# A change to a kernel

A Trainium2 kernel in Tile. Each change is traced through the code before it is run; then its result is given, and at the end why.

## The inputs

From the reference program:

~~~python
D_MODEL = 1024
BATCH = 1
SEQ = 512
DEPTH = 2
RET_HEADS = 4
RET_DK = 128
RET_DV = 128
FOX_HEADS = 8
FOX_DH = 64
D_FF = 2816
CHUNK = 128
Q_BLOCK = 128
ROPE_BASE = 10000.0
EPS = 1e-6
RET_QK = RET_HEADS * RET_DK
RET_V = RET_HEADS * RET_DV
FOX_W = FOX_HEADS * FOX_DH
IN_SPLITS = (RET_QK, RET_QK, RET_V, RET_V, FOX_W, FOX_W, FOX_W, FOX_HEADS, D_MODEL, D_MODEL)
IN_COLS = sum(IN_SPLITS)
BLOCK = 128
NORM_EPS = 1e-6
SWA_WINDOW = 128
SWA_HEADS = 4
SWA_KV_HEADS = 2
SWA_HEAD_DIM = 64
CONV_WIDTH = 256
CONV_K = 3
MLA_HEADS = 4
MLA_Q_RANK = 256
MLA_KV_RANK = 128
MLA_NOPE_DIM = 64
MLA_ROPE_DIM = 32
MLA_V_DIM = 64
ROPE_THETA = 10000.0
SB_HEADS = 4
SB_HEAD_DIM = 64
GROUP_WIDTH = 256
N_GROUPS = 4
D_MIX = GROUP_WIDTH * N_GROUPS
A_Q = SWA_HEADS * SWA_HEAD_DIM
A_KV = SWA_KV_HEADS * SWA_HEAD_DIM
SB_W = SB_HEADS * SB_HEAD_DIM
D_IN = int(sum(IN_SIZES))
SPLIT_IDX = [int(v) for v in np.cumsum(IN_SIZES)[:-1]]
_drawn_inputs = setup_inputs
def setup_inputs(seed=0):
    out = dict(first_inputs(seed))
    for name, value in second_inputs(seed + 1).items():
        if name != "x":
            out[name + "_2"] = value
    return out
def setup_inputs(seed=0):
    import zlib
    import numpy as np
    out = dict(_drawn_inputs(seed))
    spreads = {}
    factors = {'ret_norm': 3.362,
     'norm_ffn2': 2.733,
     'attn_sinks_2': 8.0,
     'conv_b_2': 8.0,
     'mla_q_norm_2': 5.922,
     'mla_kv_norm_2': 3.596}
    for name, (base, spread) in spreads.items():
        noise = np.random.default_rng([zlib.crc32(name.encode()), seed]).standard_normal(out[name].shape)
        drawn = base * np.exp(spread * noise) if base else spread * noise
        out[name] = __import__('jax').numpy.asarray(drawn.astype(out[name].dtype))
    for name, factor in factors.items():
        out[name] = (out[name] * factor).astype(out[name].dtype)
    return out
~~~

## The kernel

This version passes the check below. Parts that the changes do not touch are left out, as marked.

~~~python
from contextlib import ExitStack
from itertools import islice
import numpy as np
import concourse.bass as bass
import concourse.tile as tile
from concourse import mybir
from concourse._compat import with_exitstack
F32 = mybir.dt.float32
F32R = mybir.dt.float32r
I32 = mybir.dt.int32
AF = mybir.ActivationFunctionType
ALU = mybir.AluOpType
AX = mybir.AxisListType
PSUM = bass.MemoryType.PSUM
P = 128
S = 512
D = 1024
NK = 8
NF = 22
EPS = 1e-6
NEG = -1.0e30
SMALL = {}
def _small_layout():
    off = 0
    def add(name, n):
        nonlocal off
        SMALL[name] = (off, n)
        off += n
# ... lines 29 to 45 left out
N_SMALL = _small_layout()
CST = {"ident": (0, 128), "T": (128, 512), "caus": (640, 128), "swa": (768, 256),
       "sadd": (1024, 128), "tri": (1152, 128), "smul": (1280, 128), "negones": (1408, 128)}
N_CST = 1536
WC = 1056
HALVES = (slice(0, 256), slice(256, 512))
WB = 4
def weave(main, fill, ratio):
    acc = 0.0
    for _ in main:
        acc += ratio
        while acc >= 1.0:
            acc -= 1.0
            if next(fill, None) is None:
                acc = -1e9
    drain(fill)
def drain(gen):
    for _ in gen:
        pass
def ahead(gens):
    gens = [iter(g) for g in gens]
    for i, g in enumerate(gens):
        if i == 0:
            next(g)
            yield 1
        for n, _ in enumerate(g):
            if n == 3 and i + 1 < len(gens):
                next(gens[i + 1])
            yield 1
def chain(*gens):
    for g in gens:
        yield from g
class Order:
    def __init__(self, tc, engine):
        self.tc, self.engine, self.last = tc, engine, None
    def __enter__(self):
        self.start = len(self.tc.nc.cur_bb.bb.instructions)
    def __exit__(self, *exc):
        for i in self.tc.nc.cur_bb.bb.instructions[self.start:]:
            if i.engine == self.engine:
                if self.last is not None:
                    self.tc.add_manual_dep(i, self.last.name, mybir.DependencyInfo(mybir.DependencyClass.NoSync, mybir.DependencyReason.DATA),
                                           reason="order")
                self.last = i
        return False
class Net:
    def __init__(self, ctx, tc, a):
# ... lines 93 to 95 left out
        self.cp = en(tc.tile_pool(name="const", bufs=1))
        self.xp = en(tc.tile_pool(name="xp", bufs=1))
        self.xgp = en(tc.tile_pool(name="xgp", bufs=16))
        self.wr = en(tc.tile_pool(name="wr", bufs=3))
        self.wh = en(tc.tile_pool(name="wh", bufs=WB))
        self.wl = en(tc.tile_pool(name="wl", bufs=WB))
        self.tp = en(tc.tile_pool(name="tp", bufs=6))
        self.rp = en(tc.tile_pool(name="rp", bufs=1))
        self.sp = en(tc.tile_pool(name="sp", bufs=2))
        self.ps = en(tc.tile_pool(name="ps", bufs=4, space=PSUM))
        cp = self.cp
        self.small = cp.tile([P, N_SMALL], F32, name="small")
        nc.scalar.dma_start(out=self.small, in_=a["small"])
        self.x = [self.xp.tile([P, S], F32, name=f"x{k}", tag=f"x{k}") for k in range(NK)]
        self.onesf = cp.tile([P, P], F32, name="onesf")
        nc.vector.memset(self.onesf, 1.0)
        self.one = self.onesf[:, 0:1]
    def constants(self):
        nc, cp, a = self.nc, self.cp, self.a
        self.identf = cp.tile([P, P], F32, name="identf")
        nc.sync.dma_start(out=self.identf, in_=a["cst"][:, 0:128])
        self.smul = cp.tile([P, P], F32, name="smul")
        o = CST["smul"][0]
        nc.sync.dma_start(out=self.smul, in_=a["cst"][:, o:o + 128])
        self.r = {}
        for nm in ("ident", "T", "caus", "swa", "sadd", "tri", "negones"):
            o, n = CST[nm]
            raw = self.t(name="craw")
            nc.sync.dma_start(out=raw[:, :n], in_=a["cst"][:, o:o + n])
            t = cp.tile([P, n], F32R, name=f"r_{nm}")
            nc.scalar.copy(t, raw[:, :n])
            self.r[nm] = t
    def t(self, name="t"):
        return self.tp.tile([P, S], F32, tag="t", name=name)
    PS_BUFS = {"mm": 3, "s": 2, "tp": 2, "pv": 1}
    def pst(self, tag, name="ps"):
        return self.ps.tile([P, S], F32, tag=tag, bufs=self.PS_BUFS[tag], name=name)
    def mmps(self):
        return self.pst("mm", "mmps")
    def col(self, name, i):
        o, _ = SMALL[name]
        return self.small[:, o + i:o + i + 1]
    def cols(self, name):
        o, n = SMALL[name]
        return self.small[:, o:o + n]
    def weights(self, src, n=1024):
        nc = self.nc
        raw = self.wr.tile([P, WC], F32, tag="raw", name="wraw")
        nc.sync.dma_start(out=raw[:, :n], in_=src)
        m = n // 2
        halves = []
        for i in range(2):
            r = raw[:, i * m:i * m + m]
            hi = self.wh.tile([P, WC // 2], F32R, tag="hi", name="whi")[:, :m]
            nc.scalar.copy(hi, r)
            lo = self.wl.tile([P, WC // 2], F32R, tag="lo", name="wlo")[:, :m]
            nc.vector.tensor_tensor(out=lo, in0=r, in1=hi.bitcast(F32), op=ALU.subtract)
            halves.append((hi, lo))
        def get(c, w):
            hi, lo = halves[c // m]
            c %= m
            return hi[:, c:c + w], lo[:, c:c + w]
        return get
    def acc(self, out, items, start=True, stop=True):
        mm = self.nc.tensor.matmul
        n = len(items)
        for i, (lh, ll, rh, rl) in enumerate(items):
            mm(out, lhsT=lh, rhs=rh, start=start and i == 0, stop=False)
            mm(out, lhsT=lh, rhs=rl, start=False, stop=False)
            mm(out, lhsT=ll, rhs=rh, start=False, stop=stop and i == n - 1)
    def split(self, hi, lo, src):
        self.nc.scalar.copy(hi, src)
        self.nc.vector.tensor_tensor(out=lo, in0=src, in1=hi.bitcast(F32), op=ALU.subtract)
    def split_scaled(self, hi, lo, src, scale):
        self.nc.scalar.activation(hi, src, AF.Copy, scale=scale)
        self.nc.vector.scalar_tensor_tensor(out=lo, in0=src, scalar=scale, in1=hi.bitcast(F32),
                                            op0=ALU.mult, op1=ALU.subtract)
    def rsqrt(self, out, ms, n):
        nc = self.nc
        y = self.sp.tile([P, 16], F32, tag="ny", name="ny")[:, :n]
        b = self.sp.tile([P, 16], F32, tag="nb", name="nb")[:, :n]
# ... lines 177 to 179 left out
        nc.vector.tensor_tensor(out=b, in0=b, in1=ms, op=ALU.mult)
        p = self.sp.tile([P, 16], F32, tag="np", name="np")[:, :n]
        nc.vector.tensor_scalar(out=p, in0=b, scalar1=0.375, scalar2=-1.25, op0=ALU.mult, op1=ALU.add)
        nc.vector.tensor_tensor(out=p, in0=p, in1=b, op=ALU.mult)
        nc.vector.scalar_tensor_tensor(out=y, in0=p, scalar=1.875, in1=y, op0=ALU.add, op1=ALU.mult)
        nc.vector.tensor_tensor(out=b, in0=y, in1=y, op=ALU.mult)
        nc.vector.scalar_tensor_tensor(out=b, in0=b, scalar=-0.5, in1=ms, op0=ALU.mult, op1=ALU.mult)
        nc.vector.scalar_tensor_tensor(out=out, in0=b, scalar=1.5, in1=y, op0=ALU.add, op1=ALU.mult)
    def colsum(self, out, *sqs):
        for i, sq in enumerate(sqs):
            n = sq.shape[-1] // 128
            for j in range(n):
                self.nc.tensor.matmul(out[:, j:j + 1], lhsT=sq[:, 128 * j:128 * j + 128], rhs=self.one,
                                      start=i == 0 and j == 0, stop=i == len(sqs) - 1 and j == n - 1)
    def bcast(self, out_ps, r):
        for j in range(r.shape[-1]):
            self.nc.tensor.transpose(out_ps[:, 128 * j:128 * j + 128], r[:, j:j + 1].to_broadcast([P, P]), self.identf)
    def smallcol(self, tag, n=4):
        return self.sp.tile([P, n], F32, tag=tag, name=tag)
    def norm_begin(self):
        self.xg = []
        self.sq = None
        self.sq2 = None
    def norm_half(self, k, gain, c):
        nc = self.nc
        if c.start == 0:
            self.xg.append(tuple(self.xgp.tile([P, S], F32R, tag="xg", name=n) for n in ("xh", "xl")))
        hi, lo = self.xg[k]
        self.split_scaled(hi[:, c], lo[:, c], self.x[k][:, c], gain)
        if k == 0:
            nc.scalar.activation(self.sq[:, c], self.x[k][:, c], AF.Square)
        else:
            q = self.t("sq")[:, c]
            nc.scalar.activation(q, self.x[k][:, c], AF.Square)
            nc.gpsimd.tensor_tensor(out=self.sq[:, c], in0=self.sq[:, c], in1=q, op=ALU.add)
    def norm_tile(self, k, gain, second=None):
        hi = self.xgp.tile([P, S], F32R, tag="xg", name="xh")
        lo = self.xgp.tile([P, S], F32R, tag="xg", name="xl")
        self.split_scaled(hi, lo, self.x[k], gain)
        self.xg.append((hi, lo))
        self.sq = self.add_square(self.sq, self.x[k])
        if second is not None:
            self.sq2 = self.add_square(self.sq2, self.x[k], scale=second)
    def add_square(self, acc, src, scale=1.0):
        nc = self.nc
        if acc is None:
            acc = self.t("sqa")
            nc.scalar.activation(acc, src, AF.Square, scale=scale)
            return acc
        q = self.t("sq")
        nc.scalar.activation(q, src, AF.Square, scale=scale)
        nc.gpsimd.tensor_tensor(out=acc, in0=acc, in1=q, op=ALU.add)
        return acc
    def rs_from(self, sq, width, tag, times=None, cs=None):
        nc = self.nc
        if cs is None:
            cs = self.pst("tp", "cs")
        sqs = sq if isinstance(sq, list) else [sq]
        n = sqs[0].shape[-1] // 128
        self.colsum(cs, *sqs)
        ms = self.smallcol("ms")[:, :n]
        nc.vector.tensor_scalar(out=ms, in0=cs[:, 0:n], scalar1=1.0 / width, scalar2=EPS, op0=ALU.mult, op1=ALU.add)
        r = self.smallcol(tag)[:, :n]
        self.rsqrt(r, ms, n)
        if times is not None:
            nc.vector.tensor_scalar(out=r, in0=r, scalar1=times, scalar2=None, op0=ALU.mult)
        return r
    def bc_sbuf(self, r, tag="rsb", pool=None, tile_of=None, bank="pv"):
        b = self.pst(bank, "bc")
        self.bcast(b, r)
        t = tile_of() if tile_of else (pool or self.rp).tile([P, S], F32, tag=tag, name=tag)
        self.nc.scalar.copy(t, b)
        return t
    def norm_end(self):
        self.rs = self.rs_from(self.sq, D, "rs")
        self.rsb = self.bc_sbuf(self.rs)
    def items(self, w, xs, base=0):
        return [w(base + 128 * k, 128) + xs[k] for k in range(len(xs))]
    def proj(self, src, xs=None, w=None):
        w = w or self.weights(src)
        ps = self.mmps()
        self.acc(ps, self.items(w, xs or self.xg))
        return ps
    def ffn(self, w_in, w_out, next_gain, last=False, first=False):
        nc = self.nc
        with self.tc.tile_pool(name="ffn", bufs=1) as up:
            us = []
            w0 = None
            if first:
                self.norm_begin()
                for k in range(NK):
                    nc.sync.dma_start(out=self.x[k], in_=self.a["xT"][k])
                    if k == 0:
                        w0 = self.weights(w_in[0])
                for k in range(NK):
                    self.norm_tile(k, self.col("nf10", k))
            xg = self.xg
            for i in range(NF):
                pa = self.proj(w_in[2 * i], xg, w0 if i == 0 else None)
                pb = self.proj(w_in[2 * i + 1], xg)
                if i == 0:
                    if first:
# ... lines 282 to 287 left out
                t2 = self.t("t2")
                nc.vector.tensor_tensor(out=t2, in0=pb, in1=rsb, op=ALU.mult)
                nc.vector.tensor_tensor(out=t2, in0=t1, in1=t2, op=ALU.mult)
                hi = up.tile([P, S], F32R, tag="u", bufs=2 * NF, name="uh")
                lo = up.tile([P, S], F32R, tag="u", bufs=2 * NF, name="ul")
                self.split(hi, lo, t2)
                us.append((hi, lo))
            if last:
                self.norm2_begin()
            else:
                self.norm_begin()
            n = 0
            for m in range(8):
                ps = self.mmps()
                for k in range(NF):
                    if n % 8 == 0:
                        wt = self.weights(w_out[n // 8])
                    self.acc(ps, [wt(128 * (n % 8), 128) + us[k]], start=k == 0, stop=k == NF - 1)
                    n += 1
                nc.vector.scalar_tensor_tensor(out=self.x[m], in0=ps, scalar=0.5, in1=self.x[m], op0=ALU.mult, op1=ALU.add)
                if last:
                    self.norm_tile(m, self.gfp[:, m:m + 1], self.col("nfin", m))
                else:
                    self.norm_tile(m, next_gain(m))
    def scale_rows(self, t, r, on_act):
        if on_act:
            self.nc.scalar.activation(t, t, AF.Copy, scale=r)
        else:
            self.nc.vector.tensor_scalar(out=t, in0=t, scalar1=r, scalar2=None, op0=ALU.mult)
    def softmax(self, ps, t, scale, bias=None):
        nc = self.nc
        mx = self.sp.tile([P, 1], F32, tag="mx", bufs=4, name="mx")
        if bias is not None:
            nc.vector.tensor_tensor_reduce(out=t, in0=ps, in1=bias, scale=1.0, scalar=-3.0e38, op0=ALU.add, op1=ALU.max, accum_out=mx)
            src = t
        else:
            nc.vector.tensor_reduce(out=mx, in_=ps, axis=AX.X, op=ALU.max)
            src = ps
        sm = self.sp.tile([P, 1], F32, tag="sm", bufs=4, name="sm")
        nc.vector.tensor_scalar(out=mx, in0=mx, scalar1=-scale, scalar2=None, op0=ALU.mult)
        nc.scalar.activation(t, src, AF.Exp, bias=mx, scale=scale, accum_out=sm)
        nc.vector.reciprocal(out=sm, in_=sm)
        self.scale_rows(t, sm, bias is None)
    def causal_pair(self, q_of, k_of, v_of, scale, bias, prob, ptile, evac):
        nc = self.nc
        mm = nc.tensor.matmul
        T = {}
        def place(e, i):
            key, o = ((("a", e), 0), (("m",), 256 * e), (("a", e), 128), (("b", e), 0))[i]
            if key not in T:
                T[key] = prob()
            return T[key][:, o:o + 128 * (i + 1)]
        def logits(i):
            n = 128 * (i + 1)
            sc = [self.pst("s", "sc")[:, :n] for _ in range(2)]
            ops = []
            for e in range(2):
                (qh, ql), (kh, kl) = q_of(e, slice(128 * i, n)), k_of(e, n)
                ops.append([(qh, kh), (qh, kl), (ql, kh)])
            for s3 in range(3):
                for e in range(2):
                    mm(sc[e], lhsT=ops[e][s3][0], rhs=ops[e][s3][1], start=s3 == 0, stop=False)
            for e in range(2):
                mm(sc[e][:, n - 128:n], lhsT=self.r["ident"], rhs=self.r["caus"], start=False, stop=True)
            for e in range(2):
                self.softmax(sc[e], place(e, i), scale, None if bias is None else bias[e][:, :n])
        def bank(kb, half, pv):
            qs = [i for i in (2 * half, 2 * half + 1) if i >= kb]
            w = 128 * len(qs)
            tp = self.pst("tp", "ptp")[:, :2 * w]
            for e in range(2):
                for n, i in enumerate(qs):
# ... lines 360 to 376 left out
    def mix(self, l, next_gain):
        nc, a = self.nc, self.a
        xg = self.xg
        w = a["mix_w"][l]
        C = {"rq": 0, "rk": 4, "rg": 8, "fq": 12, "fk": 16, "gr": 20, "gf": 28}
        with self.tc.tile_pool(name="mix", bufs=1) as mp:
            BUFS = {"A": 10, "c": 2, "v": 8, "qk": 10, "pt": 8, "raw": 8, "gt": 4}
            def mt(tag, dt=F32R, name=None):
                return mp.tile([P, S], dt, tag=tag, bufs=BUFS[tag], name=name or tag)
            def tok(src, n, banks, tts):
                ws = [self.weights(src[c][:, :4 * n], 4 * n) for c in range(2)]
                for tt in tts:
                    for k in range(NK):
                        sl = slice(128 * tt, 128 * tt + 128)
                        self.acc(banks[tt], [(xg[k][0][:, sl], xg[k][1][:, sl]) + ws[k // 4](n * (k % 4), n)],
                                 start=k == 0, stop=k == NK - 1)
            def v_evac(res, banks, half, rs):
                for tt in range(4):
                    c = slice(256 * half, 256 * half + 256)
                    self.split_scaled(res[tt][0][:, c], res[tt][1][:, c], banks[tt][:, 0:256], rs[:, tt:tt + 1])
            def pair_banks():
                b = [self.mmps(), self.mmps()]
                return [b[tt // 2][:, 256 * (tt % 2):256 * (tt % 2) + 256] for tt in range(4)]
# ... lines 400 to 405 left out
            z = self.sp.tile([P, 4, 8], F32, tag="ffz", name="ffz")
            e = self.sp.tile([P, 4, 8], F32, tag="ffe", name="ffe")
# ... lines 408 to 423 left out
            T = self.r["T"]
# ... lines 425 to 437 left out
            rcs = self.sp.tile([P, 16], F32, tag="rcs", name="rcs")
# ... lines 439 to 480 left out
            def ret_gate(h):
                ps = self.proj(w[C["rg"] + h], xg)
                g = self.t("g")
                nc.vector.tensor_tensor(out=g, in0=ps, in1=rsb, op=ALU.mult)
                th = self.t("th")
                nc.scalar.activation(th, g, AF.Tanh, scale=0.5)
                nc.vector.scalar_tensor_tensor(out=g, in0=th, scalar=1.0, in1=g, op0=ALU.add, op1=ALU.mult)
                nc.vector.scalar_tensor_tensor(out=raw[h], in0=raw[h], scalar=self.col(f"rn{l}", h), in1=g, op0=ALU.mult, op1=ALU.mult)
                yield 1
            def ret_norm():
                rr = self.smallcol("rr", 16)
                self.rsqrt(rr, rcs, 16)
                nc.vector.tensor_scalar(out=rr, in0=rr, scalar1=0.5, scalar2=None, op0=ALU.mult)
                for h in range(4):
                    b = self.pst("tp", "rbc")
                    self.bcast(b, rr[:, 4 * h:4 * h + 4])
                    nc.vector.tensor_tensor(out=raw[h], in0=raw[h], in1=b, op=ALU.mult)
                yield 1
            fv = []
            def fv_proj(half):
                if not fv:
                    fv.extend((mt("v"), mt("v")) for _ in range(4))
                fb = pair_banks()
                tok(a["mix_v"][l][2 + half], 256, fb, range(4))
                yield 1
                v_evac(fv, fb, half, rs)
                yield 1
            fqk = {}
            def fox_proj(p):
                r2 = fqk[p] = []
                for nm in ("fq", "fk"):
                    ps = self.proj(w[C[nm] + p], xg)
                    t = self.t("fqk")
                    nc.vector.tensor_tensor(out=t, in0=ps, in1=rsb, op=ALU.mult)
                    hi, lo = mt("qk"), mt("qk")
                    self.split(hi, lo, t)
                    r2.append((hi, lo))
                    yield 1
            yt = {}
            def fox_attn(p):
# ... lines 521 to 532 left out
                def rows(e):
                    return slice(64 * e, 64 * e + 64)
                def evac(half, pv):
                    for e in range(2):
                        nc.scalar.copy(yt[p][rows(e), 256 * half:256 * half + 256], pv[rows(e), 256 * e:256 * e + 256])
# ... lines 538 to 542 left out
            gates = {}
            def gate(nm, m, tile_of):
                ps = self.proj(w[C[nm] + m], xg)
                g = tile_of()
                nc.vector.tensor_tensor(out=g, in0=ps, in1=rsb, op=ALU.mult)
                nc.scalar.activation(g, g, AF.Tanh, scale=0.5)
                gates[nm, m] = g
                yield 1
# ... lines 551 to 607 left out
    def trig(self, cos, sin, ang):
        nc = self.nc
        nc.scalar.activation(cos, ang, AF.Abs)
        nc.vector.tensor_scalar(out=cos, in0=cos, scalar1=-1.0, scalar2=float(np.pi / 2), op0=ALU.mult, op1=ALU.add)
        nc.scalar.activation(cos, cos, AF.Sin)
        nc.scalar.activation(sin, ang, AF.Sin)
    def rope_tables(self, hp):
        nc, a = self.nc, self.a
        frq = hp.tile([P, 18], F32, name="frq")
# ... lines 617 to 619 left out
        self.cosq = hp.tile([P, S], F32, name="cosq")
        self.sinq = hp.tile([P, S], F32, name="sinq")
# ... lines 622 to 624 left out
        self.reduce_angle(ang, lambda dt, n: self.tp.tile([P, S], dt, tag="t", name=n))
        self.trig(self.cosq, self.sinq, ang)
        nc.vector.tensor_scalar(out=self.sinq, in0=self.sinq, scalar1=frq[:, 17:18], scalar2=None, op0=ALU.mult)
        pc = hp.tile([P, 4], I32, name="pc")
        nc.sync.dma_start(out=pc, in_=a["posc"])
        pf = hp.tile([P, 4], F32, name="pf")
        nc.vector.tensor_copy(pf, pc)
        self.cosk = hp.tile([P, 4, 16], F32, name="cosk")
        self.sink = hp.tile([P, 4, 16], F32, name="sink")
        nc.vector.tensor_tensor(out=self.sink, in0=pf.unsqueeze(2).to_broadcast([P, 4, 16]),
                                in1=frq[:, 0:16].unsqueeze(1).to_broadcast([P, 4, 16]), op=ALU.mult)
        self.reduce_angle(self.sink, lambda dt, n: self.tp.tile([P, S], dt, tag="t", name=n)[:, :64].rearrange("p (j c) -> p j c", j=4))
        self.trig(self.cosk, self.sink, self.sink)
    def hybrid(self, l, hp, rbp, out):
        nc, a = self.nc, self.a
        xg = self.xg
        w = a["hyb_w"][l]
        ident = self.r["ident"]
        mm = nc.tensor.matmul
        C = {"cq": 0, "ckv": 2, "aq": 3, "ak": 5, "dq": 6, "dk": 8, "bb": 10, "bc": 12, "bx": 14, "gate": 16}
        BUFS = {"qk": 13, "v": 10, "y": 8, "pt": 4, "pr": 8}
        def ht(tag, dt=F32R, name=None):
            return hp.tile([P, S], dt, tag=tag, bufs=BUFS[tag], name=name or tag)
# ... lines 648 to 728 left out
        def gate(i):
            ps = self.proj(w[C["gate"] + i], xg)
            g = self.t("g")
            nc.vector.tensor_tensor(out=g, in0=ps, in1=rsb, op=ALU.mult)
            th = self.t("th")
            tanhs.append(nc.scalar.activation(th, g, AF.Tanh, scale=0.5))
            y[i] = ht("y", F32)
            nc.vector.scalar_tensor_tensor(out=y[i], in0=th, scalar=1.0, in1=g, op0=ALU.add, op1=ALU.mult)
            yield 1
        zs = {}
        def residual_norm():
            rs0b = self.bc_sbuf(rs0, "rsb2", rbp)
            yield 1
            for m in range(NK):
                self.tc.keep_in_program_order(nc.vector.scalar_tensor_tensor(
                    out=self.x[m], in0=self.x[m], scalar=self.col("nfin", m), in1=rs0b, op0=ALU.mult, op1=ALU.mult))
                yield 1
        def group(gi, ts, bank="tp"):
            sqs = []
            for t in ts:
                q = self.t("gsq")
                nc.scalar.activation(q, t, AF.Square)
                sqs.append(q)
            gated(gi, ts)
            b = self.pst(bank, "gbc")
            r = self.rs_from(sqs, 256, "gr", 0.5, b)
            yield 1
            self.bcast(b, r)
            for i in (2 * gi, 2 * gi + 1):
                nc.vector.tensor_tensor(out=y[i], in0=y[i], in1=b, op=ALU.mult)
            yield 1
        def gated(gi, ts):
            for i, t in enumerate(ts):
                i += 2 * gi
                nc.vector.scalar_tensor_tensor(out=y[i], in0=t, scalar=self.col(f"ngrp{l}", i), in1=y[i], op0=ALU.mult, op1=ALU.mult)
        def operand(gi, tag):
            for i in (2 * gi, 2 * gi + 1):
                zs[i] = ht(tag, F32R, "zh"), ht(tag, F32R, "zl")
                self.split(*zs[i], y[i])
            yield 1
        def scaled(src, scale):
            ps = self.proj(src, xg)
            t = self.t("pq")
            if scale == 1.0:
                nc.vector.tensor_tensor(out=t, in0=ps, in1=rsb, op=ALU.mult)
            else:
                nc.vector.scalar_tensor_tensor(out=t, in0=ps, scalar=scale, in1=rsb, op0=ALU.mult, op1=ALU.mult)
            hi, lo = ht("qk"), ht("qk")
            self.split(hi, lo, t)
            return hi, lo
# ... lines 779 to 783 left out
        def swa():
            ya = hp.tile([P, 2, S], F32, tag="dq0", bufs=1, name="ya")
            for i in range(4):
# ... lines 787 to 790 left out
                for g in range(2):
# ... lines 792 to 799 left out
                    mx = self.sp.tile([P, 2], F32, tag="amx", bufs=4, name="amx")
                    sm = self.sp.tile([P, 2], F32, tag="asm", bufs=4, name="asm")
                    es = self.sp.tile([P, 2], F32, tag="aes", bufs=4, name="aes")
# ... lines 803 to 860 left out
        def mla_rope():
            ps = self.mmps()
            self.acc(ps, [mla["uq"](384 * k + 256, 128) + cq[k] for k in range(2)])
            t, sw = self.t("mr"), self.t("msw")
            nc.vector.tensor_tensor(out=t, in0=ps, in1=rqb, op=ALU.mult)
            nc.vector.stream_shuffle(out=sw, in_=t, mask=swap)
            nc.vector.tensor_tensor(out=sw, in0=sw, in1=self.sinq, op=ALU.mult)
            nc.vector.tensor_tensor(out=t, in0=t, in1=self.cosq, op=ALU.mult)
            nc.vector.tensor_tensor(out=t, in0=t, in1=sw, op=ALU.add)
            mla["r"] = t
            yield 1
        def mla_query(p):
            ps = self.mmps()
            self.acc(ps, [mla["uq"](384 * k + 128 * p, 128) + cq[k] for k in range(2)])
            for e in range(2):
                h = 2 * p + e
                t = self.t("mq")
                nc.vector.tensor_tensor(out=t[0:64], in0=ps[64 * e:64 * e + 64], in1=rqb[64 * e:64 * e + 64], op=ALU.mult)
                nc.scalar.copy(t[64:96], mla["r"][32 * h:32 * h + 32])
                qh, ql = ht("qk"), ht("qk")
                self.split(qh[0:96], ql[0:96], t[0:96])
                mla["q", h] = qh, ql
            yield 1
        yc = []
        def mla_attn(p):
            yt = ht("v", F32, "yc")
            yc.append(yt)
            def rows(e):
                return slice(64 * e, 64 * e + 64)
            def evac(half, pv):
                for e in range(2):
                    nc.scalar.copy(yt[rows(e), 256 * half:256 * half + 256], pv[rows(e), 256 * e:256 * e + 256])
            def v_of(kb):
                c = 256 * (kb % 2) + 128 * p
                hi, lo = mla["v"][kb // 2]
                return hi[:, c:c + 128], lo[:, c:c + 128]
            yield from self.causal_pair(
                lambda e, q: tuple(v[0:96, q] for v in mla["q", 2 * p + e]),
                lambda e, n: tuple(v[0:96, :n] for v in mla["k", 2 * p + e]),
                v_of, 96.0 ** -0.5, None, lambda: ht("pr", F32), lambda: ht("pt"), evac)
        dqk = {}
        qpad = []
        def stick_pad():
            for i in range(2):
                v = hp.tile([P, 2, S], F32R, tag=f"dq{i}", bufs=1, name="dq")
                for e in range(2):
                    nc.gpsimd.memset(v[64 - 64 * e:128 - 64 * e, e].bitcast(F32), 0.0)
                qpad.append(v)
        def steps(src, evac):
            wt = self.weights(src)
            yield 1
            ps = self.mmps()
            for k in range(NK):
                self.acc(ps, [wt(128 * k, 128) + xg[k]], start=k == 0, stop=k == NK - 1)
                if k < NK - 1:
                    yield 1
            evac(ps)
            yield 1
        def stick_key(p):
            def evac(ps):
                t = self.t("pq")
                nc.vector.tensor_tensor(out=t, in0=ps, in1=rsb, op=ALU.mult)
                dqk["k", p] = ht("qk"), ht("qk")
                self.split(*dqk["k", p], t)
            return steps(w[C["dk"] + p], evac)
        def stick_query(p):
            def evac(ps):
                t = dqk["q", p] = self.t("pq")
                nc.vector.scalar_tensor_tensor(out=t, in0=ps, scalar=0.125, in1=rsb, op0=ALU.mult, op1=ALU.mult)
            return steps(w[C["dq"] + p], evac)
        def stick_pads(p):
            for e in range(2):
                bs = slice(64 * e, 64 * e + 64)
                self.split(qpad[0][bs, e], qpad[1][bs, e], dqk["q", p][bs])
            yield 1
        yd = [None, None]
        nl, zs_, pvs, hl = {}, {}, {}, {}
        def both(t, w):
            return t.rearrange("p (e c) -> p e c", e=2)[:, :, 256 - w:]
        def width(half, kb):
            return 128 * (2 * half + 2 - max(2 * half, kb))
        def stick_logits(u):
            p, half, kb = u
            w_ = width(half, kb)
            q0 = max(2 * half, kb)
            qs, ks = slice(128 * q0, 128 * q0 + w_), slice(128 * kb, 128 * kb + 128)
            z = zs_[u] = self.pst(("s", "tp")[len(zs_) % 2], "dz")
            z3 = both(z, w_)
            (qh, ql), (kh, kl) = qpad, dqk["k", p]
            for i, (lh, r) in enumerate(((kh, qh), (kh, ql), (kl, qh))):
                mm(z3, lhsT=lh[:, ks], rhs=r[:, :, qs], start=i == 0, stop=i == 2 and kb < 2 * half)
            if kb >= 2 * half:
                mm(z3[:, :, 0:128], lhsT=ident, rhs=self.r["sadd"].unsqueeze(1).to_broadcast([P, 2, P]), start=False, stop=True)
            t = hp.tile([P, S], F32, tag="lk", bufs=2, name="lk")
            t3 = both(t, w_)
            nc.scalar.activation(t3, z3, AF.Abs)
            table(nc.scalar.activation(t3, t3, AF.Exp, scale=-1.0))
            table(nc.scalar.activation(t3, t3, AF.Ln, bias=self.one))
            nc.vector.scalar_tensor_tensor(out=t3, in0=z3, scalar=0.0, in1=t3, op0=ALU.max, op1=ALU.add)
            nl[u] = ht("pr"), ht("pr")
            self.split(both(nl[u][0], w_), both(nl[u][1], w_), t3)
        def stick_probs(u):
# ... lines 963 to 966 left out
            top = kb == 2 * half + 1
            for i, v in enumerate(nl[u]):
                mm(z3, lhsT=self.r["tri"], rhs=both(v, w_), start=False, stop=top and i == 1, skip_group_check=True)
            for k2 in range(kb + 1, 2 * half + 2):
                w2 = width(half, k2)
                for i, v in enumerate(nl[p, half, k2]):
                    mm(both(z, w2), lhsT=self.r["negones"], rhs=both(v, w2), start=False, stop=k2 == 2 * half + 1 and i == 1,
                       skip_group_check=True)
            t = self.t("sa")
            t3 = both(t, w_)
            table(nc.scalar.activation(t3, z3, AF.Exp))
            hl[u] = both(ht("pt"), w_), both(ht("pt"), w_)
            self.split(*hl[u], t3)
        def stick_values(u):
            p, half, kb = u
            if yd[p] is None:
                yd[p] = ht("v", F32, "yd")
            c = 256 * (kb % 2) + 128 * p
            vh, vl = dv[kb // 2][0][:, c:c + 128], dv[kb // 2][1][:, c:c + 128]
            top = kb == 2 * half + 1
            if top:
                pvs[p, half] = self.pst("pv", "dpv")
            pv = pvs[p, half]
            p3 = both(pv, width(half, kb))
            h3, l3 = hl[u]
            if kb == 2 * half:
                mm(p3[:, :, 0:128], lhsT=vh, rhs=h3[:, :, 0:128], start=False, stop=False)
                mm(p3[:, :, 128:], lhsT=vh, rhs=h3[:, :, 128:], start=False, stop=False)
            else:
                mm(p3, lhsT=vh, rhs=h3, start=top, stop=False)
            mm(p3, lhsT=vh, rhs=l3, start=False, stop=False)
            mm(p3, lhsT=vl, rhs=h3, start=False, stop=kb == 0)
            if kb == 0:
                for e in range(2):
                    bs = slice(64 * e, 64 * e + 64)
                    nc.scalar.copy(yd[p][bs, 256 * half:256 * half + 256], pv[bs, 256 * e:256 * e + 256])
        def stick(fills, hooks):
            units = [(p, half, kb) for p in range(2) for half, kb in ((0, 1), (0, 0), (1, 3), (1, 2), (1, 1), (1, 0))]
            order = Order(self.tc, mybir.EngineType.PE)
            n = len(units)
            for i in range(n + 2):
                for g in hooks.get(i, ()):
                    drain(g)
                for stage in range(3):
                    with order:
                        if stage == 0 and i < n:
                            stick_logits(units[i])
                        if stage == 1 and 2 <= i:
                            stick_values(units[i - 2])
                        if stage == 2 and 1 <= i <= n:
                            stick_probs(units[i - 1])
                    with order:
                        for _ in range(fills[i][stage]):
                            next(fill, None)
                if i == n // 2 - 1:
                    with order:
                        for _ in range(99):
                            if ("q", 1) in dqk:
                                break
                            next(fill)
                    drain(stick_pads(1))
        H1 = 10
        FS = [(1, 1, 1)] * 6 + [(2, 2, 2)] * 4 + [(1, 1, 1)] * 4
        yb = []
        def conv(i):
            u, t = self.t("cu"), ht("v", F32, "yb")
            cw = [self.col(f"cw{l}", 2 * j + i) for j in range(3)]
            def one(ps):
                nc.vector.tensor_tensor(out=u, in0=ps, in1=rsb, op=ALU.mult)
                nc.vector.tensor_tensor(out=u, in0=u, in1=rsb, op=ALU.mult)
            def two(ps):
                nc.vector.tensor_tensor(out=u, in0=ps, in1=u, op=ALU.mult)
                nc.vector.tensor_scalar(out=t, in0=u, scalar1=cw[2], scalar2=None, op0=ALU.mult)
                nc.vector.scalar_tensor_tensor(out=t[:, 1:], in0=u[:, :511], scalar=cw[1], in1=t[:, 1:], op0=ALU.mult, op1=ALU.add)
                nc.vector.scalar_tensor_tensor(out=t[:, 2:], in0=u[:, :510], scalar=cw[0], in1=t[:, 2:], op0=ALU.mult, op1=ALU.add)
            def three(ps):
                nc.vector.tensor_tensor(out=u, in0=ps, in1=rsb, op=ALU.mult)
                nc.vector.scalar_tensor_tensor(out=t, in0=t, scalar=self.col(f"cb{l}", i), in1=u, op0=ALU.add, op1=ALU.mult)
                yb.append(t)
            return ahead([steps(w[C[nm] + i], f) for nm, f in (("bc", one), ("bx", two), ("bb", three))])
        pre = []
        def set_table():
            with ExitStack() as st:
                for i in tanhs:
                    st.enter_context(self.tc.issue_after(i.ins))
                pre.append(nc.scalar.preload_act_table_set("natural_log_exp_and_others"))
            yield 1
        def table(i):
            self.tc.add_manual_dep(i.ins, pre[0].ins.name, mybir.DependencyInfo(mybir.DependencyClass.NoSync, mybir.DependencyReason.DATA),
                                   reason="table set")
        rn = residual_norm() if l == 0 else iter(())
        rn0 = [islice(rn, 1)] if l == 0 else []
        drain(chain(gate(0), gate(1)))
        weave(swa(), chain(mla_values(), mla_rope(), mla_query(0), mla_query(1), gate(4), gate(5), gate(6), gate(7), gate(2), gate(3), *rn0), 0.6)
        drain(set_table())
        stick_pad()
        weave(mla_attn(0), chain(stick_key(0), stick_query(0), stick_pads(0)), 2.0)
        weave(mla_attn(1), conv(0), 3.0)
        os_, outs, wts = {}, {}, {}
        early = (0, 1, 4, 5, 2, 3)
        def out_tile(m):
            os_[m] = ht("y", F32, "o")
        def out_early(m):
            wts[m] = self.weights(a["hyb_out"][l][m])
            yield 1
            outs[m] = self.mmps()
            for n, k in enumerate(early):
                self.acc(outs[m], [wts[m](128 * k, 128) + zs[k]], start=n == 0, stop=n == 5)
                yield 1
        def out_square(m, c):
            q = ht("v", F32, "sq")[:, c]
            nc.scalar.activation(q, os_[m][:, c], AF.Square)
            return q
        fill = chain(ahead([stick_key(1), stick_query(1), conv(1)]), ahead([out_early(0), out_early(1)]))
        hooks = {}
        if l == 0:
            for i in range(2, 10):
                hooks[i] = [islice(rn, 1)]
        for i, g in ((2, group(2, yc, "mm")), (3, operand(0, "qk")), (4, operand(2, "qk")), (H1, group(1, yb, "mm")), (H1, operand(1, "v"))):
            hooks.setdefault(i, []).append(g)
        stick(FS, hooks)
        drain(fill)
        sqs = []
        for t in yd:
            q = self.t("gsq")
            nc.scalar.activation(q, t, AF.Square)
            sqs.append(q)
        gated(3, yd)
        drain(operand(3, "pr"))
        out2 = {}
        for m in range(2):
            out2[m] = self.pst("s", "wo2")
            self.acc(out2[m], [wts[m](128 * k, 128) + zs[k] for k in (6, 7)])
        r = self.rs_from(sqs, 256, "gr", 0.5)
        b = self.bc_sbuf(r, tile_of=lambda: ht("pt", F32, "gb"))
        for i in (6, 7):
            nc.vector.tensor_tensor(out=y[i], in0=y[i], in1=b, op=ALU.mult)
        drain(operand(3, "pr"))
        sq = None
        for m in range(6):
            out_tile(m)
            if m < 2:
                nc.vector.tensor_tensor(out=os_[m], in0=out2[m], in1=b, op=ALU.mult)
                nc.vector.tensor_tensor(out=os_[m], in0=outs[m], in1=os_[m], op=ALU.add)
            else:
                wt = self.weights(a["hyb_out"][l][m])
                ps = self.mmps()
                self.acc(ps, [wt(128 * k, 128) + zs[k] for k in early + (6, 7)])
                nc.scalar.copy(os_[m], ps)
            q = out_square(m, slice(0, S))
            if sq is None:
                sq = q
            else:
                nc.gpsimd.tensor_tensor(out=sq, in0=sq, in1=q, op=ALU.add)
        wts = [self.weights(a["hyb_out"][l][m]) for m in (6, 7)]
        out_tile(6)
        out_tile(7)
        if l == 0:
            self.norm_begin()
            self.sq = ht("v", F32, "sqh")
        pin = self.tc.keep_in_program_order
        def project(c, sqs):
            sqs.append(sq[:, c])
            for m in (6, 7):
                ps = self.mmps()[:, 0:256]
                self.acc(ps, [wts[m - 6](128 * k, 128) + tuple(v[:, c] for v in zs[k]) for k in range(8)])
                nc.scalar.copy(os_[m][:, c], ps)
                sqs.append(out_square(m, c))
                yield 1
        def residual(c, sqs):
            pb = self.pst("pv", "pb")[:, 0:256]
            self.bcast(pb, self.rs_from(sqs, D, "rsp"))
            yield 1
            for k in range(NK):
                o, x = os_[k][:, c], self.x[k][:, c]
                pin(nc.vector.scalar_tensor_tensor(out=o, in0=o, scalar=self.col(f"npost{l}", k), in1=pb, op0=ALU.mult, op1=ALU.mult))
                pin(nc.vector.tensor_tensor(out=x, in0=x, in1=o, op=ALU.add))
                if l == 0:
                    self.norm_half(k, self.col("npre1", k), c)
                else:
                    nc.sync.dma_start(out=out[k][:, c], in_=x)
                yield 1
        first_sqs, second_sqs = [], []
        drain(project(HALVES[0], first_sqs))
        drain(project(HALVES[1], second_sqs))
        drain(residual(HALVES[0], first_sqs))
        drain(residual(HALVES[1], second_sqs))
    def norm2_begin(self):
        nc = self.nc
        self.norm_begin()
        self.gfp = self.cp.tile([P, 8], F32, name="gfp")
        nc.vector.tensor_tensor(out=self.gfp, in0=self.cols("nfin"), in1=self.cols("npre0"), op=ALU.mult)
@with_exitstack
def tile_kernel(ctx: ExitStack, tc: tile.TileContext, a: dict, out: bass.AP):
    net = Net(ctx, tc, a)
    for l in range(2):
        net.ffn(a["ffn1_in"][l], a["ffn1_out"][l], lambda k: net.col(f"nmx{l}", k), first=l == 0)
        net.mix(l, lambda k: net.col(f"nf2{l}", k))
        net.ffn(a["ffn2_in"][l], a["ffn2_out"][l], lambda k: net.col("nf11", k), last=l == 1)
    with tc.tile_pool(name="hyb", bufs=1) as hp, tc.tile_pool(name="rbp", bufs=2) as rbp:
        net.rope_tables(hp)
        for l in range(2):
            net.hybrid(l, hp, rbp, out)
def _pack(w):
    *b, k, m = w.shape
    w = w.reshape(*b, k // P, P, m // P, P)
    n = len(b)
    return np.ascontiguousarray(w.transpose(*range(n), n + 2, n + 1, n, n + 3)).reshape(*b, m // P, P, k)
def _pack_ffn_in(w):
    p = _pack(w)
    f = p.shape[1] // 2
    return np.ascontiguousarray(np.stack([p[:, :f], p[:, f:]], axis=2)).reshape(p.shape)
def _pack_ffn_out(w):
    p = _pack(w).reshape(2, 8, P, NF, P).transpose(0, 1, 3, 2, 4).reshape(2, NF, 8, P, P)
    return np.ascontiguousarray(p.transpose(0, 1, 3, 2, 4)).reshape(2, NF, P, 1024)
def _rope_table():
    half = 64
    inv = np.power(10000.0, -np.arange(0, 128, 2).astype(np.float64) / 128).astype(np.float32)
    ang = (np.arange(S, dtype=np.float32)[None, :] * inv[:, None]).astype(np.float64)
    c, s = np.cos(ang), np.sin(ang)
    return np.stack([np.concatenate([c, c]), np.concatenate([-s, s])]).astype(np.float32)
def _decay_table():
    lg = np.log1p(-np.exp2(-5.0 - np.arange(4.0)))
    d = np.arange(S)[None, :] - np.arange(P)[:, None]
    return np.stack([np.where(d >= 0, np.exp(g * np.maximum(d, 0)), 0.0) * 128.0 ** -0.5 for g in lg]).astype(np.float32)
# ... lines 1192 to 1194 left out
    def put(name, v):
        o, n = CST[name]
        c[:, o:o + n] = v
# ... lines 1198 to 1208 left out
def _layout(inp):
    f = {k: np.asarray(v) for k, v in inp.items()}
    a = {}
    a["xT"] = np.ascontiguousarray(f["x"][0].T).reshape(NK, P, S)
    a["ffn1_in"] = _pack_ffn_in(f["w_ffn1_in"])
    a["ffn1_out"] = _pack_ffn_out(f["w_ffn1_out"])
# ... lines 1215 to 1217 left out
    o = np.cumsum([0, 512, 512, 512, 512, 512, 512, 512, 8, 1024, 1024])
    part = {n: w[:, :, o[i]:o[i + 1]] for i, n in enumerate(("rq", "rk", "rv", "rg", "fq", "fk", "fv", "ff", "gr", "gf"))}
    a["mix_w"] = np.concatenate([_pack(part[n]) for n in ("rq", "rk", "rg", "fq", "fk", "gr", "gf")], axis=1)
    mv = np.zeros((2, 4, 2, P, WC), np.float32)
    ffk = part["ff"].reshape(2, 2, 4, P, 8).transpose(0, 1, 3, 2, 4)
    for i, n in enumerate(("rv", "fv")):
        v = part[n].reshape(2, 2, 4, P, 2, 256).transpose(0, 4, 1, 3, 2, 5)
        for h in range(2):
            if i == 0 and h == 0:
                mv[:, 0] = np.concatenate([v[:, 0], ffk], -1).reshape(2, 2, P, WC)
            else:
                mv[:, 2 * i + h, :, :, :1024] = v[:, h].reshape(2, 2, P, 1024)
    a["mix_v"] = mv
# ... lines 1231 to 1235 left out
    def put(name, v):
        o, n = SMALL[name]
        sm[:, o:o + n] = v
    def colsof(v):
        return v.reshape(-1, P).T
    for l in range(2):
        put(f"nf1{l}", colsof(f["norm_ffn1"][l]))
        put(f"nmx{l}", colsof(f["norm_mix"][l]))
        put(f"nf2{l}", colsof(f["norm_ffn2"][l]))
        put(f"rn{l}", colsof(f["ret_norm"][l]))
        put(f"bf{l}", f["b_forget"][l][None, :])
    put("nfin", colsof(f["norm_final"]))
    order = np.concatenate([np.arange(64) + 64 * h for h in (0, 2, 1, 3)])
    full = np.concatenate([order, np.arange(256, 1024)])
    for l in range(2):
# ... lines 1251 to 1253 left out
        put(f"ngrp{l}", colsof(f["group_norm_2"][l][full]))
        put(f"npost{l}", colsof(f["norm_post_2"][l]))
        put(f"cw{l}", colsof(f["conv_w_2"][l].reshape(-1)))
        put(f"cb{l}", colsof(f["conv_b_2"][l]))
        put(f"snk{l}", f["attn_sinks_2"][l][None, :])
    w = f["w_in_2"]
    names = ("aq", "ak", "av", "bb", "bc", "bx", "cq", "ckv", "kr", "dq", "dk", "dv", "gate")
    o = np.cumsum([0, 256, 128, 128, 256, 256, 256, 256, 128, 32, 256, 256, 256, 1024])
    part = {n: w[:, :, o[i]:o[i + 1]] for i, n in enumerate(names)}
    part["aq"] = part["aq"][:, :, order]
    part["gate"] = part["gate"][:, :, full]
    a["hyb_w"] = np.concatenate([_pack(part[n]) for n in ("cq", "ckv", "aq", "ak", "dq", "dk", "bb", "bc", "bx", "gate")], axis=1)
    kvd = np.concatenate([part["av"], part["dv"], part["kr"]], axis=2)
    a["hyb_kvd"] = kvd.reshape(2, 4, 2, P, 416).transpose(0, 1, 3, 2, 4).reshape(2, 4, P, 832)
# ... lines 1268 to 1271 left out
    a["hyb_ukv"] = kv.transpose(0, 1, 3, 2, 4).reshape(2, P, 512)
    a["hyb_out"] = _pack(f["w_out_2"][:, full])
    pos = f["positions_2"].reshape(S)
    a["posb"] = np.broadcast_to(pos, (P, S))
# ... lines 1276 to 1279 left out
    frq[:, 16] = np.tile(fr, 8)
    frq[:, 17] = np.tile(np.repeat([-1.0, 1.0], 16), 4)
# ... lines 1282 to 1285 left out
_OUT = ((NK, P, S), "float32")
def kernel(**inputs):
# ... lines 1288 to 1291 left out
    for name, v in _layout(inputs).items():
        v = np.ascontiguousarray(v)
        arrays[f"in_{name}_dram"] = v
        aps[name] = nc.dram_tensor(f"in_{name}_dram", v.shape, mybir.dt.from_np(v.dtype), kind="ExternalInput").ap()
    out = nc.dram_tensor("out_0_dram", _OUT[0], mybir.dt.from_np(np.dtype(_OUT[1])), kind="ExternalOutput").ap()
# ... lines 1297 to 1302 left out
~~~

## The check

Each version is built for the chip and then run in the instruction-level simulator with its race detector on. The run must end, and the outputs must be finite and agree with the reference within bounds. A version can fail by a data race, a semaphore race, a deadlock, NaN or inf, wrong values, a read of memory that it has not written, or a refusal by the build. The simulator fills memory that was never written with NaN and refuses most reads of bytes that still belong to an earlier tile. Tile gives a tile its slot at its first write; tiles of one tag take their slots in the order in which the code first writes them, while other ready work may be reordered; a deadlock over slots is found when the kernel is built.

## Change 1, to the kernel above

~~~diff
--- before.py
+++ after.py
@@ -204,14 +204,17 @@
         nc = self.nc
         if c.start == 0:
             self.xg.append(tuple(self.xgp.tile([P, S], F32R, tag="xg", name=n) for n in ("xh", "xl")))
-        hi, lo = self.xg[k]
-        self.split_scaled(hi[:, c], lo[:, c], self.x[k][:, c], gain)
+        nc.scalar.activation(self.xg[k][0][:, c], self.x[k][:, c], AF.Copy, scale=gain)
         if k == 0:
             nc.scalar.activation(self.sq[:, c], self.x[k][:, c], AF.Square)
         else:
             q = self.t("sq")[:, c]
             nc.scalar.activation(q, self.x[k][:, c], AF.Square)
             nc.gpsimd.tensor_tensor(out=self.sq[:, c], in0=self.sq[:, c], in1=q, op=ALU.add)
+    def norm_half_low(self, k, gain, c):
+        hi, lo = self.xg[k]
+        return self.nc.vector.scalar_tensor_tensor(out=lo[:, c], in0=self.x[k][:, c], scalar=gain, in1=hi[:, c].bitcast(F32),
+                                                   op0=ALU.mult, op1=ALU.subtract)
     def norm_tile(self, k, gain, second=None):
         hi = self.xgp.tile([P, S], F32R, tag="xg", name="xh")
         lo = self.xgp.tile([P, S], F32R, tag="xg", name="xl")
@@ -1026,7 +1029,7 @@
                             next(fill)
                     drain(stick_pads(1))
         H1 = 10
-        FS = [(1, 1, 1)] * 6 + [(2, 2, 2)] * 4 + [(1, 1, 1)] * 4
+        FS = [(1, 1, 1)] * 6 + [(2, 2, 2)] * 4 + [(1, 2, 1)] * 2 + [(1, 1, 0)] * 2
         yb = []
         def conv(i):
             u, t = self.t("cu"), ht("v", F32, "yb")
@@ -1043,7 +1046,7 @@
                 nc.vector.tensor_tensor(out=u, in0=ps, in1=rsb, op=ALU.mult)
                 nc.vector.scalar_tensor_tensor(out=t, in0=t, scalar=self.col(f"cb{l}", i), in1=u, op0=ALU.add, op1=ALU.mult)
                 yb.append(t)
-            return ahead([steps(w[C[nm] + i], f) for nm, f in (("bc", one), ("bx", two), ("bb", three))])
+            return [steps(w[C[nm] + i], f) for nm, f in (("bc", one), ("bx", two), ("bb", three))]
         pre = []
         def set_table():
             with ExitStack() as st:
@@ -1061,27 +1064,29 @@
         drain(set_table())
         stick_pad()
         weave(mla_attn(0), chain(stick_key(0), stick_query(0), stick_pads(0)), 2.0)
-        weave(mla_attn(1), conv(0), 3.0)
+        weave(mla_attn(1), ahead(conv(0)), 2.5)
         os_, outs, wts = {}, {}, {}
         early = (0, 1, 4, 5, 2, 3)
         def out_tile(m):
             os_[m] = ht("y", F32, "o")
-        def out_early(m):
-            wts[m] = self.weights(a["hyb_out"][l][m])
-            yield 1
-            outs[m] = self.mmps()
-            for n, k in enumerate(early):
-                self.acc(outs[m], [wts[m](128 * k, 128) + zs[k]], start=n == 0, stop=n == 5)
-                yield 1
+        def out_early():
+            wts[0] = self.weights(a["hyb_out"][l][0])
+            yield 1
+            for n, ks in enumerate(((0, 1, 4, 5), (2, 3))):
+                for m in range(2):
+                    if n == 0:
+                        outs[m] = self.mmps()
+                        if m == 0:
+                            wts[1] = self.weights(a["hyb_out"][l][1])
+                    for k in ks:
+                        self.acc(outs[m], [wts[m](128 * k, 128) + zs[k]], start=k == 0, stop=k == 3)
+                        yield 1
         def out_square(m, c):
             q = ht("v", F32, "sq")[:, c]
             nc.scalar.activation(q, os_[m][:, c], AF.Square)
             return q
-        fill = chain(ahead([stick_key(1), stick_query(1), conv(1)]), ahead([out_early(0), out_early(1)]))
+        fill = ahead([stick_key(1), stick_query(1), *conv(1), out_early()])
         hooks = {}
-        if l == 0:
-            for i in range(2, 10):
-                hooks[i] = [islice(rn, 1)]
         for i, g in ((2, group(2, yc, "mm")), (3, operand(0, "qk")), (4, operand(2, "qk")), (H1, group(1, yb, "mm")), (H1, operand(1, "v"))):
             hooks.setdefault(i, []).append(g)
         stick(FS, hooks)
@@ -1097,8 +1102,10 @@
         for m in range(2):
             out2[m] = self.pst("s", "wo2")
             self.acc(out2[m], [wts[m](128 * k, 128) + zs[k] for k in (6, 7)])
-        r = self.rs_from(sqs, 256, "gr", 0.5)
-        b = self.bc_sbuf(r, tile_of=lambda: ht("pt", F32, "gb"))
+        bp = self.pst("pv", "gb")
+        self.bcast(bp, self.rs_from(sqs, 256, "gr", 0.5, bp))
+        b = ht("pt", F32, "gb")
+        nc.scalar.copy(b, bp)
         for i in (6, 7):
             nc.vector.tensor_tensor(out=y[i], in0=y[i], in1=b, op=ALU.mult)
         drain(operand(3, "pr"))
@@ -1110,9 +1117,10 @@
                 nc.vector.tensor_tensor(out=os_[m], in0=outs[m], in1=os_[m], op=ALU.add)
             else:
                 wt = self.weights(a["hyb_out"][l][m])
-                ps = self.mmps()
+                ps = self.pst("tp" if m < 4 else "mm", "wo")
                 self.acc(ps, [wt(128 * k, 128) + zs[k] for k in early + (6, 7)])
                 nc.scalar.copy(os_[m], ps)
+                drain(islice(rn, 2))
             q = out_square(m, slice(0, S))
             if sq is None:
                 sq = q
@@ -1137,14 +1145,21 @@
             pb = self.pst("pv", "pb")[:, 0:256]
             self.bcast(pb, self.rs_from(sqs, D, "rsp"))
             yield 1
-            for k in range(NK):
-                o, x = os_[k][:, c], self.x[k][:, c]
-                pin(nc.vector.scalar_tensor_tensor(out=o, in0=o, scalar=self.col(f"npost{l}", k), in1=pb, op0=ALU.mult, op1=ALU.mult))
-                pin(nc.vector.tensor_tensor(out=x, in0=x, in1=o, op=ALU.add))
-                if l == 0:
-                    self.norm_half(k, self.col("npre1", k), c)
-                else:
-                    nc.sync.dma_start(out=out[k][:, c], in_=x)
+            for n in range(NK + 2):
+                if n < NK:
+                    o = os_[n][:, c]
+                    pin(nc.vector.scalar_tensor_tensor(out=o, in0=o, scalar=self.col(f"npost{l}", n), in1=pb, op0=ALU.mult, op1=ALU.mult))
+                if 1 <= n <= NK:
+                    k = n - 1
+                    x = self.x[k][:, c]
+                    pin(nc.vector.tensor_tensor(out=x, in0=x, in1=os_[k][:, c], op=ALU.add))
+                    if l == 0:
+                        self.norm_half(k, self.col("npre1", k), c)
+                    else:
+                        nc.sync.dma_start(out=out[k][:, c], in_=x)
+                if l == 0 and n >= 2:
+                    k = n - 2
+                    pin(self.norm_half_low(k, self.col("npre1", k), c))
                 yield 1
         first_sqs, second_sqs = [], []
         drain(project(HALVES[0], first_sqs))
~~~

### Trace

1. The diff in order.
 - `norm_half` keeps the ACT write of the high part; the new `norm_half_low` holds the DVE write of the low part (tag "xg", 16 slots).
 - `FS` tail changes to `[(1, 2, 1)] * 2 + [(1, 1, 0)] * 2`.
 - `conv` returns a list of three `steps` generators; `weave(mla_attn(1), ahead(conv(0)), 2.5)`.
 - `out_early` becomes one generator over both m ("mm" banks, `wts`, `zs`).
 - `fill` becomes one flat `ahead`; the `rn` hooks are removed.
 - The group 3 sum and broadcast move to one "pv" bank.
 - The output tiles for m=2,3 take "tp" banks, and `drain(islice(rn, 2))` follows each of m=2..5.
 - `residual` becomes a skewed loop over `NK + 2`.

2. `norm_half` and `norm_half_low`. Are the bytes of `hi` and `lo` written before use? `self.xg.append(...)` happens in `norm_half` when `c.start == 0`; `norm_half_low(k)` runs later and reads `hi[:, c]`, written by `nc.scalar.activation(self.xg[k][0][:, c], ...)` for the same k and c. The operands are as `split_scaled` built them: F32 x, a [P,1] gain column, `hi.bitcast(F32)`, F32R output, all in SBUF on DVE. Each half is written separately, and the second `residual` call covers columns 256 to 511. All bytes of both tiles get a writer.

3. Slots of "xg". First writes now come as hi0, hi1, lo0, hi2, lo1, and so on to hi7, lo6, lo7: sixteen tiles for sixteen slots. Could a slot still be held? The old sixteen are read by projections through `xg`; the printed ones (gates, stick key and query, conv) are all issued before `drain(fill)` ends. None of the old tiles' readers depends on a new tile, so the releases do not form a cycle.

4. Stick schedule by count. `steps` yields 1 + 7 + 1 = 9. In `ahead` the first generator gives 9 yields and each later one 8, its first `next` being taken at n == 3. Key ends at 9, query at 17, bc at 25, bx at 33, bb at 41. `out_early` has 1 + 12 yields, hence 12 more: total 53.
 `FS`: i=0..5 uses 18, i=6..9 uses 24 (42), i=10,11 uses 8 (50), i=12,13 uses 4 (54). Length is 6+4+2+2 = 14 = n + 2, so `fills[i]` stays in range. At i=5 the loop `if ("q", 1) in dqk: break` finds the key set at step 17. `next(fill, None)` absorbs the 54th.

5. Are `yb` and `zs` present at trace time? `group(1, yb, "mm")` runs at i=10; `three` of conv(1) ran in step 41 inside i=9, and conv(0) was drained by `weave`, so `yb` has two tiles. Step 42, still in i=9, uses `zs[0]`, set by the i=3 hook. Steps 44 and 45 use `zs[4]`, `zs[5]`, set at i=4. Step 50 is the first with k=2, at i=11; `operand(1, "v")` set `zs[2]` and `zs[3]` at i=10. No key is missing.

6. Accumulation flags. For each m the order is 0,1,4,5 then 2,3. `start=k == 0` falls on the first, `stop=k == 3` on the last. The two groups interleave, and the Trainium skill's PSUM page says a second `first_mm` in one bank clears the first group's bits. Each `outs[m]` is its own `[P, S]` F32 tile, 2048 bytes, a whole bank, so neither start touches the other.

7. "mm" slots, three of them. First writes go bb's bank, `outs[0]` (step 42), group 1's bank (i=10 hook), `outs[1]` (step 46). At `outs[1]` the holders are `outs[0]` and perhaps group 1's bank; bb's bank is freed by the DVE read in `three`. Does the PE `Order` close a cycle? Group 1's sums need `yb`, which comes from steps at or before 41, already earlier in that order; its transposes are outside `with order` and need only DVE work. Step 50 needs `zs[2]`, which needs group 1, which needs nothing at or after step 50. No cycle.

8. Weight slots: "hi" and "lo" have `WB = 4`, two weights at once. `wts[0]` is requested at n == 3 of bb, when bx is finished, so bb and `wts[0]` fill all four. `wts[1]` is requested in step 42 after bb's last matmul. Both then live to `out2`, and no other `weights` call stands between: the next is at m=2, after `out2`'s reads of k=6,7. The order of requests agrees with the releases.

9. "t" slots. `u` is written in step 25 (i=7) and last read in step 41 (i=9). Flattening gives conv the same positions as the nested form: 9+8, then 25 yields less one, also 41. Meanwhile only one "sa" tile per unit takes a slot in that span, each released by its own split. Six slots suffice there.

10. Where does `rn` end up? It yields once for `rs0b`, taken by `rn0`, then eight times for x. Four drains of 2, at m=2,3,4,5, make eight, so x[0..7] are all scaled before `residual` reads x. For l=1 `rn` is `iter(())`. `rs0b` lives longer in `rbp`; the printed lines between allocate no further tile there. Lines that allocate `rsb` are left out, but they precede this span or belong to the next layer.

11. Group 3 on "pv". `bp` is taken, then `rs_from(..., bp)` puts four sums in columns 0 to 3, `ms` reads them on DVE, and the transposes overwrite the bank. Can a transpose overtake the read? It needs `r`, computed from `ms`. The one "pv" slot was held by `dpv`, freed by the ACT copies into `yd`, which precede the squares that feed these sums. `nc.scalar.copy(b, bp)` then frees it for `pb`. This is a legal PSUM read by ACT.

12. "tp" for m=2,3: two slots, last held by stick `z` tiles whose final reader is the Exp in `stick_probs` (its middle lines left out; the Exp is printed). The copies to `os_` free them before the `cs` of `residual`. m=4,5 take "mm" while `outs[0]`, `outs[1]` are read at m=0,1, earlier and independent of them.

13. `residual` loop. n=0 scales o0. n=1 scales o1, adds x0, writes hi0. n=2: o2, x1, hi1, then lo0. n=8: x7, hi7, lo6. n=9: lo7. All indices stay in 0..7. The pins put lo0 after x1 on DVE; lo0 waits for ACT's hi0, which waits for x0's add, earlier in the pinned order. ACT squares need a "t" slot, freed by the Pool add, which reads `self.sq` written by ACT at k=0. No edge runs back. For l=1 the output DMA follows its add.

14. Weighing: no fault was met. The riskiest new access is step 50's read of `zs[2]`, closed by `(H1, operand(1, "v"))` at i=10 against the count of 50. Left-out lines leave some doubt about slots in `rbp`. The forecast is that the version passes.

Verdict before the run: it passes the check (chance of passing: 88 in 100).

### Result

The version passed the check.

## Why change 1 passed

A near version deadlocked:

~~~text
DeadlockException: Deadlock detected!
Tile dq_22847 (needed by I-22848, InstMemset from kernel.py::910) is waiting for a slot of tag 'dq1' of pool 'hyb' (bufs=1); all of that tag's slots are held by dq_19697.
Tile whi_20675 (needed by I-20676, InstTensorCopy from kernel.py::150) is waiting for a slot of tag 'hi' of pool 'wh' (bufs=4); all of that tag's slots are held by whi_20587, whi_20591, whi_20597, whi_20601.
Tile wraw_21109 (needed by I-21110, InstDMACopy from kernel.py::144) is waiting for a slot of tag 'raw' of pool 'wr' (bufs=3); all of that tag's slots are held by wraw_20673, wraw_21025, wraw_21067.
[cut]
~~~

From that version to this one:

~~~diff
--- before.py
+++ after.py
@@ -1047,5 +1047,5 @@
                 nc.vector.scalar_tensor_tensor(out=t, in0=t, scalar=self.col(f"cb{l}", i), in1=u, op0=ALU.add, op1=ALU.mult)
                 yb.append(t)
-            return ahead([steps(w[C[nm] + i], f) for nm, f in (("bc", one), ("bx", two), ("bb", three))])
+            return [steps(w[C[nm] + i], f) for nm, f in (("bc", one), ("bx", two), ("bb", three))]
         pre = []
         def set_table():
@@ -1065,5 +1065,5 @@
         stick_pad()
         weave(mla_attn(0), chain(stick_key(0), stick_query(0), stick_pads(0)), 2.0)
-        weave(mla_attn(1), conv(0), 2.5)
+        weave(mla_attn(1), ahead(conv(0)), 2.5)
         os_, outs, wts = {}, {}, {}
         early = (0, 1, 4, 5, 2, 3)
@@ -1071,6 +1071,5 @@
             os_[m] = ht("y", F32, "o")
         def out_early():
-            for m in range(2):
-                wts[m] = self.weights(a["hyb_out"][l][m])
+            wts[0] = self.weights(a["hyb_out"][l][0])
             yield 1
             for n, ks in enumerate(((0, 1, 4, 5), (2, 3))):
@@ -1078,4 +1077,6 @@
                     if n == 0:
                         outs[m] = self.mmps()
+                        if m == 0:
+                            wts[1] = self.weights(a["hyb_out"][l][1])
                     for k in ks:
                         self.acc(outs[m], [wts[m](128 * k, 128) + zs[k]], start=k == 0, stop=k == 3)
@@ -1085,5 +1086,5 @@
             nc.scalar.activation(q, os_[m][:, c], AF.Square)
             return q
-        fill = ahead([stick_key(1), stick_query(1), conv(1), out_early()])
+        fill = ahead([stick_key(1), stick_query(1), *conv(1), out_early()])
         hooks = {}
         for i, g in ((2, group(2, yc, "mm")), (3, operand(0, "qk")), (4, operand(2, "qk")), (H1, group(1, yb, "mm")), (H1, operand(1, "v"))):
~~~

The place where it could most easily have broken is the order of `weights` requests in the filler. Tags "hi" and "lo" have `WB = 4` slots each, and one `weights` call takes two of each. `wts[0]` and `wts[1]` are read until `out2`, and among their readers the k = 2 and 3 products of `out_early` need `zs[2]` and `zs[3]`, hence `bb` through `group(1, yb, "mm")`.

In the near version `conv(1)` is one generator, so the outer `ahead` starts `out_early` at n == 3 of `conv(1)`, when only `bc` and `bx` have requested weights. `out_early` then requests both `wts` together: four halves. `bb` comes after them and finds none free; `wts` cannot end before `bb`. The message fits: `whi_20675` waits for 'hi', held by `whi_20587, whi_20591, whi_20597, whi_20601`, likely the two `wts` (the owners are not named). The 'raw' and 'dq1' waits are likely consequences.

Here `*conv(1)` makes `bb` its own entry, so `wts[0]` is requested at n == 3 of `bb`, after `bb` holds its slots, and `wts[1]` after `bb`'s last matmul. Either change alone would likely do (not run). That slots of one tag are taken in code order is stated under "The check"; that they are freed only after the last reader fits the message.

On a chip. No chip run of this version is shown, and a pass in the simulator leaves that open.

The trace in hindsight. The forecast was right. Step 8 decided it: "`wts[0]` is requested at n == 3 of bb", so `bb` holds two "hi" slots and `wts[0]` two, and `wts[1]` follows `bb`'s last matmul. Step 4 recounts: 9, 17, 25, 33, 41, then 12 more make 53, against 54 in `FS`. Step 5's positions also hold: 42 in i=9, 44 and 45 in i=10, 50 in i=11.

Step 14 ranked the read of `zs[2]` as riskiest, while the near version broke on the slots of step 8. Steps 3, 10 and 12 rest partly on left-out lines; the pass settles their doubts about slots as far as the check reaches.

To carry over. When generators that hold weight tiles are nested or flattened in a look-ahead, list the slot requests in the order they are issued and check that no long-lived tile takes the last slots before a producer that its release depends on.
